# A change to a kernel

A Trainium2 kernel in raw Bass. Each change is traced through the code before it is run; then its result is given, and at the end why.

## The inputs

From the reference program:

~~~python
D_MODEL = 1024
BATCH = 1
SEQ = 256
DEPTH = 1
MEM_LEN = 256
NSA_HEAD_DIM = 64
NSA_WIDTH = D_MODEL // 2
NSA_HEADS = NSA_WIDTH // NSA_HEAD_DIM
NSA_KV_GROUPS = 2
NSA_Q_PER_KV = NSA_HEADS // NSA_KV_GROUPS
CMP_BLOCK = 32
CMP_STRIDE = 16
CMP_HIDDEN = 2 * NSA_HEAD_DIM
SLC_BLOCK = 64
SLC_TOPN = 16
SLC_QBLOCK = 64
WIN = 512
WIN_QBLOCK = 128
FORCE_SCORE = 1e4
HG_DK = 128
HG_DV = HG_DK
HG_HEADS = (D_MODEL - NSA_WIDTH) // HG_DK
HG_CHUNK = 64
XA_HEADS = 4
XA_HEAD_DIM = D_MODEL // XA_HEADS
PEER_HEADS = 8
PEER_NKEYS = 128
PEER_N_EXPERTS = PEER_NKEYS * PEER_NKEYS
PEER_DKEY = 128
PEER_TOPK = 16
PEER_TOKEN_BLOCK = 128
IN_SPLITS = (NSA_WIDTH,) + (NSA_KV_GROUPS * NSA_HEAD_DIM,) * 6 + (NSA_HEADS * 3,) + (HG_HEADS * HG_DK, HG_HEADS * HG_DK, HG_HEADS * HG_DV, HG_HEADS * HG_DV)
IN_COLS = sum(IN_SPLITS)
LN_EPS = 1e-5
NEG_INF = -1e30
DEEPNORM_ALPHA = (2.0 * DEPTH) ** 0.25
DEEPNORM_BETA = (8.0 * DEPTH) ** -0.25
_drawn_inputs = setup_inputs
def setup_inputs(seed: int = 0) -> dict:
    key = jax.random.key(seed)
    ks = jax.random.split(key, 18)
    def nrm(k, shape, scale):
        return jax.random.normal(k, shape, jnp.float32) * scale
    D = D_MODEL
    return {
        'x': nrm(ks[0], (BATCH, SEQ, D), 1.0),
        'mem': nrm(ks[1], (BATCH, MEM_LEN, D), 1.0),
        'w_in': nrm(ks[2], (DEPTH, D, IN_COLS), D ** -0.5),
        'cmp_pos': nrm(ks[3], (DEPTH, 2, CMP_BLOCK, NSA_HEAD_DIM), 0.1),
        'cmp_w1': nrm(ks[4], (DEPTH, 2, CMP_BLOCK * NSA_HEAD_DIM, CMP_HIDDEN), (CMP_BLOCK * NSA_HEAD_DIM) ** -0.5),
        'cmp_w2': nrm(ks[5], (DEPTH, 2, CMP_HIDDEN, NSA_HEAD_DIM), CMP_HIDDEN ** -0.5),
        'hgrn_lb_logits': nrm(ks[6], (DEPTH + 1, HG_HEADS, HG_DK), 0.5),
        'hgrn_norm_w': 1.0 + nrm(ks[7], (DEPTH, HG_HEADS, HG_DV), 0.02),
        'w_out': nrm(ks[8], (DEPTH, D, D), D ** -0.5 * DEEPNORM_BETA),
        'xa_wq': nrm(ks[9], (DEPTH, D, D), D ** -0.5),
        'xa_wkv': nrm(ks[10], (DEPTH, D, 2 * D), D ** -0.5),
        'xa_wo': nrm(ks[11], (DEPTH, D, D), D ** -0.5 * DEEPNORM_BETA),
        'peer_wq': nrm(ks[12], (DEPTH, D, PEER_HEADS * PEER_DKEY), D ** -0.5),
        'peer_subkeys': nrm(ks[13], (DEPTH, PEER_HEADS, 2, PEER_NKEYS, PEER_DKEY // 2), (PEER_DKEY // 2) ** -0.5),
        'peer_down': nrm(ks[14], (DEPTH, PEER_N_EXPERTS, D), D ** -0.5),
        'peer_up': nrm(ks[15], (DEPTH, PEER_N_EXPERTS, D), DEEPNORM_BETA),
        'ln_g': 1.0 + nrm(ks[16], (DEPTH, 3, D), 0.02),
        'ln_b': nrm(ks[17], (DEPTH, 3, D), 0.02),
    }
def setup_inputs(seed=0):
    import zlib
    import numpy as np
    out = dict(_drawn_inputs(seed))
    spreads = {}
    factors = {'hgrn_norm_w': 3.239}
    for name, (base, spread) in spreads.items():
        noise = np.random.default_rng([zlib.crc32(name.encode()), seed]).standard_normal(out[name].shape)
        drawn = base * np.exp(spread * noise) if base else spread * noise
        out[name] = jnp.asarray(drawn.astype(out[name].dtype))
    for name, factor in factors.items():
        out[name] = (out[name] * factor).astype(out[name].dtype)
    return out
~~~

## The kernel

This version passes the check below. Parts that the changes do not touch are left out, as marked.

~~~python
import numpy as np
import concourse.bass as bass
import concourse.mybir as mybir
FP32 = mybir.dt.float32
F32R = mybir.dt.float32r
BF16 = mybir.dt.bfloat16
U32 = mybir.dt.uint32
U16 = mybir.dt.uint16
ACT = mybir.ActivationFunctionType
ALU = mybir.AluOpType
AX = mybir.AxisListType
P = 128
D = 1024
S = 256
NT = S // P
KD = D // P
HD = 64
NH = 8
G = 2
REP = NH // G
CB, CS = 32, 16
NC = (S - CB) // CS + 1
HH = 4
XH = 4
PH = 8
TOPK = 16
NK = 128
E_TILES = NK * NK // P
# ... lines 29 to 42 stand in the diff
            else:
                cols = VG if name == "vg" else 512
                per = D // cols
                k = 0
                while k < KD:
                    m = min(per, KD - k)
# ... lines 49 to 52 left out
TILES, AT, USES = plan()
N1 = len(TILES)
# ... lines 55 to 57 left out
HALF = E_TILES // 2
VECTOR_READS = ("wo", "xo")
def consumers():
    count, out = [0, 0], []
    for name, kind, i, k0, m, cols, first, last, use in TILES:
# ... lines 63 to 68 left out
TAKEN, TAKEN_ALL = consumers()
UNITS = [(b, g, t) for b in range(2) for g in range(G) for t in range(NT)]
def order():
    out = []
    n = 0
    def gemm(k):
        nonlocal n
        for _ in range(k):
            out.append(("gemm", n))
            n += 1
    gemm(4)
    out.append(("blocks", 0))
    gemm(AT["hq"] - 4)
    out.append(("hidden", 0))
    gemm(1)
# ... lines 84 to 115 stand in the diff
    def __init__(self, engine, semaphore):
        self.engine, self.semaphore, self.count = engine, semaphore, 0
    def __call__(self, instruction):
        instruction.then_inc(self.semaphore, 1)
        self.count += 1
    def wait(self):
        self.engine.wait_ge(self.semaphore, self.count)
def build(nc, a):
    from contextlib import ExitStack
    ctx = ExitStack()
    with ctx:
# ... lines 127 to 137 left out
        def sem(name):
            return ctx.enter_context(nc.semaphore(name))
# ... lines 140 to 158 left out
        route_s = sb("route_s", [P, PH * NT, 2 * NK], at=score_at)
# ... lines 160 to 189 left out
        o_hi = sb("o_hi", [P, KD, S], F32R)
        o_lo = sb("o_lo", [P, KD, S], F32R)
        ln_gb = sb("ln_gb", [P, 2, D])
        xk_at = place["at"]
        xk = sb("xk", [P, KD, S])
        xT = sb("xT", [P, KD, S], at=xk_at)
        xq_at = place["at"]
        xq = sb("xq", [P, KD, S])
# ... lines 198 to 203 left out
        vg = sb("vg", [P, NT, VG])
# ... lines 205 to 212 left out
        w1 = sb("w1", [P, 2, CB // 2, P])
        x1 = sb("x1", [P, NT, D], at=w1_at)
        xo = sb("xo", [P, NT, D], at=w1_at + 8192)
        w2 = sb("w2", [P, 2, HD])
        pos = sb("pos", [P, 2, CB // 2])
# ... lines 218 to 235 left out
        hq = sb("hq", [P, HH, S])
        oh = sb("oh", [P, NT, 512], at=hq_at)
        QF = sb("QF", [P, HH, S])
        KB = sb("KB", [P, HH, S])
        Fa = sb("Fa", [P, HH * S])
        Fb = sb("Fb", [P, HH * S // 2])
        lb = sb("lb", [P, 8, HH])
        level_mask = sb("level_mask", [P, 8, P], BF16, at=w1_at + 8192)
        att = sb("att", [P, HH, NT, P])
        att_off = sb("att_off", [P, HH, P])
        hv = sb("hv", [P, NT, 512])
        hg = sb("hg", [P, NT, 512])
        norm_w = sb("norm_w", [P, 512])
        stats = sb("stats", [P, NT, 2, 6])
        mv = sb("mv", [P, NT, 2])
# ... lines 251 to 253 left out
        qryT = sb("qryT", [P, PH, S], at=xk_at)
        subk = sb("subk", [P, PH, 2 * NK], at=kv_at)
# ... lines 256 to 258 left out
        rstd2 = sb("rstd2", [P, NT, HH], at=route_at + 256)
        psG = [ps(f"psG{i}", [P, 512]) for i in range(2)]
        psS = ps("psS", [P, 1024])
        psT = ps("psT", [P, 1024])
        psO = ps("psO", [P, 1024])
        psM = psO[:, 512:1024]
        raw_in = [sem(f"raw_in{i}") for i in range(EARLY)]
        table_in = [sem(f"table_in{i}") for i in range(DEPTH)]
        hi_done, lo_done, tile_used = sem("hi_done"), sem("lo_done"), sem("tile_used")
        x_in, mem_in, const_in, comp_in = sem("x_in"), sem("mem_in"), sem("const_in"), sem("comp_in")
        rec_in, xtok_in, subk_in, ln_in = sem("rec_in"), sem("xtok_in"), sem("subk_in"), sem("ln_in")
        shift_in, out_done = sem("shift_in"), sem("out_done")
        mask_in = sem("mask_in")
        split_hi, split_lo = sem("split_hi"), sem("split_lo")
        act_took, dve_took = sem("act_took"), sem("dve_took")
        took = (act_took, dve_took)
        blocks_ready, hidden_done, hidden_out, tanh_done, gelu_ready = (
            sem("blocks_ready"), sem("hidden_done"), sem("hidden_out"), sem("tanh_done"), sem("gelu_ready"))
        cmp_done, cmp_out = sem("cmp_done"), sem("cmp_out")
        s_done, max_done, exp_done, turned, probsT_ready, pv_done, combined = (
            sem("s_done"), sem("max_done"), sem("exp_done"), sem("turned"), sem("probsT_ready"),
            sem("pv_done"), sem("combined"))
        lb_exp, lb_max = sem("lb_exp"), sem("lb_max")
        att_zero, decay_ready, level_done, level_merged, factors_ready = (
            sem("att_zero"), sem("decay_ready"), sem("level_done"), sem("level_merged"), sem("factors_ready"))
        off_ready, read_done, read_out_ready, var_ready, std_ready, rec_ready = (
            sem("off_ready"), sem("read_done"), sem("read_out_ready"), sem("var_ready"), sem("std_ready"),
            sem("rec_ready"))
        turn_done, turn_hi, turn_lo = sem("turn_done"), sem("turn_hi"), sem("turn_lo")
        norm_ready = sem("norm_ready")
        score_done, score_out = sem("score_done"), sem("score_out")
        h_out, routed = sem("h_out"), sem("routed")
        shifted, gate_exp, gate_ready, index_done, index_out = (
            sem("shifted"), sem("gate_exp"), sem("gate_ready"), sem("index_done"), sem("index_out"))
        same_ready, one_ready, gates_done, gated = (
            sem("same_ready"), sem("one_ready"), sem("gates_done"), sem("gated"))
        act_hi, act_lo = sem("act_hi"), sem("act_lo")
        dve_step = sem("dve_step")
        block = ctx.enter_context(nc.Block())
        XU = len(UNITS) + NT
        def unit(u):
            if u < len(UNITS):
                b, g, t = UNITS[u]
                return b, g, t, REP, P * (t + 1)
            if u < XU:
                return 2, 0, u - len(UNITS), NH, NC
# ... lines 305 to 316 stand in the diff
                sp.dma_start(raw[(N1 + i) % DEPTH][:], a[name][j]).then_inc(table_in[i], 16)
            with sp.Fori(0, E_TILES // DEPTH) as it:
                for i in range(DEPTH):
                    table("down", it * DEPTH + i, i, it * DEPTH + (N1 + i - DEPTH + 1))
            with sp.Fori(0, E_TILES // DEPTH) as it:
                for i in range(DEPTH):
                    table("up", it * DEPTH + i, i, it * DEPTH + (N1 + E_TILES + i - DEPTH + 1))
            for t in range(NT):
                sp.wait_ge(norm_ready, 2 * NT + t + 1)
                sp.dma_start(a["out"][t * P:(t + 1) * P, :], x2[:, t, :]).then_inc(out_done, 16)
# ... lines 327 to 342 stand in the diff
                    pool.dma_start(kcp[par * HD:(par + 1) * HD, :, g, 0:S - par],
                                   kvc[g * HD:(g + 1) * HD, :, par:S]).then_inc(shift_in, 16)
# ... lines 345 to 350 stand in the diff
            pool.dma_start(subk[:], a["subk"]).then_inc(subk_in, 16)
            pool.dma_start(iota16[:], a["iota16"]).then_inc(subk_in, 16)
            pool.wait_ge(h_out, E_TILES)
            for i, name in enumerate(("ln_g", "ln_b")):
                pool.dma_start(ln_last[:, i, :], a[name][2:3, :].broadcast_to([P, D])).then_inc(ln_in, 16)
        @block.scalar
        def _(act):
            def split(n):
# ... lines 359 to 361 left out
                act.activation(hi[n % DEPTH][:], raw[n % EARLY][:], ACT.Copy).then_inc(hi_done, 1)
            def split_table(n, i, arrived):
# ... lines 364 to 366 left out
                act.activation(hi[s][:], raw[s][:], ACT.Copy).then_inc(hi_done, 1)
            def take(n):
                name, kind, i, k0, m, cols, first, last, use = TILES[n]
# ... lines 370 to 372 left out
                if kind == "T":
                    src = psG[use % 2][:, 0:S]
                    if name == "hf":
                        act.activation(Fa[:, i * S:(i + 1) * S], src, ACT.Tanh, scale=0.5).then_inc(act_took, 1)
# ... lines 377 to 379 left out
                    dst = {"kc": kvc[:, 0, :], "vc": kvc[:, 1, :], "ks": kT[0][:], "kw": kT[1][:],
# ... lines 381 to 384 left out
                for t in range(NT):
# ... lines 386 to 391 left out
                    elif name == "hg":
                        act.activation(hg[:, t, :], src[:], ACT.Copy)
                        act.activation(hg_t[:, t, :], src[:], ACT.Tanh, scale=0.5).then_inc(act_took, 1)
                    else:
                        act.activation(xv[:, t, i * 512:(i + 1) * 512], src[:], ACT.Copy).then_inc(act_took, 1)
            def exp_unit(u):
# ... lines 398 to 401 left out
                if b == 2:
                    act.activation(probs[:, 0:NH * NC], cmp_s[:, :, :].rearrange("p h n -> p (h n)"), ACT.Exp)\
                        .then_inc(exp_done, 1)
                    return
                scale = HD ** -0.5 if b < 2 else (D // XH) ** -0.5
                for r in range(heads):
                    last = act.activation(probs[:, r * S:r * S + keys], psS[:, r * S:r * S + keys], ACT.Exp,
                                          bias=neg_max[:, u % 2, r:r + 1], scale=scale,
                                          accum_out=row_sum[:, u % 2, r:r + 1])
                last.then_inc(exp_done, 1)
            def take_probsT(u):
# ... lines 413 to 415 left out
                    act.wait_ge(pv_done, u)
                if b == 2:
                    act.activation(probsT[0:NC, 0:NH * P], psT[0:NC, 0:NH * P], ACT.Copy).then_inc(probsT_ready, 1)
# ... lines 419 to 430 stand in the diff
                        split(i + DEPTH)
                    elif i + DEPTH < N1 + AHEAD:
                        split_table(i + DEPTH, i + DEPTH - N1, 16 * ((i + DEPTH - N1) // DEPTH + 1))
                    take(i)
# ... lines 435 to 440 stand in the diff
                    act.wait_ge(hidden_out, 2)
                    act.activation(hy[:], hy[:], ACT.Tanh, scale=(2 / np.pi) ** 0.5).then_inc(tanh_done, 1)
                elif what == "compressed":
                    act.wait_ge(cmp_done, 1)
                    act.activation(kcmp[:], psM[:, 128:128 + NC], ACT.Copy)
                    act.activation(vcmp[:], psM[0:NC, 256:256 + P], ACT.Copy).then_inc(cmp_out, 1)
                elif what == "scores":
# ... lines 448 to 459 stand in the diff
                elif what == "norm":
                    w, t = i
                    act.wait_ge(var_ready, 2 + w * NT + t)
                    act.activation(std[:, t, 0:1], mv[:, t, 1:2], ACT.Sqrt).then_inc(std_ready, 1)
                elif what == "turn":
                    t = i % 2
                    dst = o_hi if i // 2 % 2 == 0 else b_hi
# ... lines 467 to 475 stand in the diff
                               ACT.Gelu).then_inc(h_out, 1)
            def ahead(j, i):
                k = (i + AHEAD) % DEPTH
                split_table(j + (N1 + AHEAD), i + AHEAD, (j + (AHEAD - k)) * (16 // DEPTH) + 16)
            def scale_gates(g, slot, half):
                act.wait_ge(same_ready, g + 1)
                for i in range(4):
                    last = act.activation(one1[slot][:, i, :], same1[slot][:, i, :], ACT.Copy,
                                          scale=gT[:, bass.ds(g * 4 + (i - half * S), 1)])
                last.then_inc(one_ready, 1)
# ... lines 486 to 490 left out
            act.activation(chosen_s[:], chosen_s[:], ACT.Exp).then_inc(gate_exp, 1)
# ... lines 492 to 495 left out
            for q in range(3):
                act.activation((i1T, i2T, gT)[q][:], psO[:, q * S:(q + 1) * S], ACT.Copy).then_inc(index_out, 1)
            for i in range(2, 4):
                activations(HALF + i, i)
                ahead(HALF + i, i)
            scale_gates(0, 0, 0)
# ... lines 502 to 509 stand in the diff
                if not first:
                    act.wait_ge(tile_used, j + (N1 + E_TILES - 3))
                act.activation(a_hi[slot][:], H[:, bass.ds(j, 1), :].rearrange("p a t -> p (a t)"), ACT.Copy)\
# ... lines 513 to 534 left out
        def _(dve):
# ... lines 536 to 600 left out
            def combine(u):
# ... lines 602 to 624 left out
                if b == 3:
                    dve.tensor_tensor(xo[:, t, :].rearrange("p (h d) -> p h d", d=width), src, by, ALU.mult)\
                        .then_inc(combined, 1)
                    return
                dst = o_acc[:, t, g * 256:g * 256 + heads * HD].rearrange("p (h d) -> p h d", d=HD)
                if b == 0:
                    dve.tensor_tensor(dst, src, by, ALU.mult).then_inc(combined, 1)
# ... lines 632 to 635 left out
                dve.tensor_tensor(dst, dst, tmp, ALU.add).then_inc(combined, 1)
            def lower_bound():
                dve.wait_ge(rec_in, 32)
                step(dve.tensor_tensor(lb[:, 4, :], lb[:, 0, :], lb[:, 1, :], ALU.max))
                step.wait()
                dve.tensor_tensor(lb[:, 2:4, :], lb[:, 0:2, :], lb[:, 4, :].unsqueeze(1).broadcast_to([P, 2, HH]),
                                  ALU.subtract).then_inc(lb_max, 1)
                dve.wait_ge(lb_exp, 1)
                step(dve.tensor_tensor(lb[:, 4, :], lb[:, 2, :], lb[:, 3, :], ALU.add))
                step.wait()
                step(dve.reciprocal(lb[:, 5, :], lb[:, 4, :]))
                step.wait()
                step(dve.tensor_tensor(lb[:, 6, :], lb[:, 2, :], lb[:, 5, :], ALU.mult))
                step.wait()
                step(dve.tensor_scalar(lb[:, 5, :], lb[:, 6, :], -0.5, 0.5, ALU.mult, ALU.add))
# ... lines 651 to 661 stand in the diff
                        rest(i + DEPTH)
# ... lines 663 to 669 stand in the diff
                        step(dve.tensor_scalar(gate[:], vg[:, :, 2 * P:VG], 1.0, 0.5, ALU.add, ALU.mult))
                    if i == AT["mk"]:
                        dve.wait_ge(act_took, TAKEN[TILES[AT["hg"]][8] + 1][1])
                        step(dve.tensor_scalar(hg_t[:], hg_t[:], 1.0, 0.5, ALU.add, ALU.mult))
                        step(dve.tensor_tensor(hg[:], hg[:], norm_w[:].unsqueeze(1).broadcast_to([P, NT, 512]),
                                               ALU.mult))
# ... lines 676 to 681 stand in the diff
                        for g in range(G):
                            src = kcp[:, kv, g, :]
                            src = bass.AP(tensor=src.tensor, offset=src.offset,
                                          ap=[list(src.ap[0]), [2, CB // 2], [CS, NC]])
                            last = dve.tensor_tensor(blk[:, kv, :, g * NC:(g + 1) * NC], src,
                                                     pos[:, kv, :].unsqueeze(2).broadcast_to([P, CB // 2, NC]),
                                                     ALU.add)
                    last.then_inc(blocks_ready, 1)
# ... lines 690 to 705 left out
                elif what == "decay":
                    dve.wait_ge(act_took, TAKEN[TILES[AT["hf"] + HH - 1][8]][1])
                    for h in range(HH):
                        step(dve.tensor_scalar(Fa[:, h * S:(h + 1) * S], Fa[:, h * S:(h + 1) * S], lb[:, 5, h:h + 1],
                                               lb[:, 7, h:h + 1], ALU.mult, ALU.add))
                    step.wait()
                    step(dve.tensor_scalar(KB[:].rearrange("p h t -> p (h t)"), Fa[:], -1.0, 1.0, ALU.mult, ALU.add))
# ... lines 713 to 745 stand in the diff
                    o3 = oh[:].rearrange("p t (h e) -> p (t h) e", e=P)
                    step(dve.tensor_tensor(t3, o3, o3, ALU.mult))
                    step.wait()
                    sd = std[:].rearrange("p t h -> p (t h)")
                    step(dve.tensor_reduce(sd, t3, AX.X, ALU.add))
# ... lines 751 to 758 left out
                    dve.tensor_tensor(oh[:], oh[:], hg[:], ALU.mult).then_inc(rec_ready, 1)
                elif what == "turn":
                    t = i % 2
                    dst, rounded = (o_lo, o_hi) if i // 2 % 2 == 0 else (b_lo, b_hi)
# ... lines 763 to 787 left out
                def ahead(i):
                    rest_table(it * 8 + (N1 + AHEAD + i), i + AHEAD)
# ... lines 790 to 857 left out
            def one_hot(g, slot, half, first=False):
                if not first:
                    dve.wait_ge(gates_done, g - 1)
                t = g * 4 - half * S
                dve.tensor_tensor(one2[slot][:], iota[:].unsqueeze(1).broadcast_to([P, 4, NK]),
                                  i2T[:, bass.ds(t, 4)].unsqueeze(2).broadcast_to([P, 4, NK]), ALU.is_equal)
                dve.tensor_tensor(same1[slot][:],
                                  iota[:, half * HALF:(half + 1) * HALF].unsqueeze(1).broadcast_to([P, 4, HALF]),
                                  i1T[:, bass.ds(t, 4)].unsqueeze(2).broadcast_to([P, 4, HALF]), ALU.is_equal)\
                    .then_inc(same_ready, 1)
            def apply_gates(g, slot, half):
                dve.wait_ge(gates_done, g + 1)
                h = H[:, half * HALF:(half + 1) * HALF, bass.ds(g * 4 - half * S, 4)].rearrange("p j t -> p t j")
                dve.tensor_tensor(h, psO[:, slot * 512:slot * 512 + 4 * HALF].rearrange("p (t j) -> p t j", j=HALF),
                                  h, ALU.mult).then_inc(gated, 1)
            dve.wait_ge(index_out, 3)
            one_hot(0, 0, 0, True)
            for i in range(4):
                one_hot(i + 1, (i + 1) % 2, 0, i == 0)
                if i == 0:
                    dve.wait_ge(h_out, HALF)
# ... lines 879 to 888 left out
            def rest_act(j, slot, first=False):
                dve.wait_ge(act_hi, j + 1)
                if not first:
                    dve.wait_ge(tile_used, j + (N1 + E_TILES - 3))
                dve.tensor_tensor(a_lo[slot][:], H[:, bass.ds(j, 1), :].rearrange("p a t -> p (a t)"),
                                  a_hi[slot][:].bitcast(FP32), ALU.subtract).then_inc(act_lo, 1)
            for i in range(4):
                rest_act(i, i, True)
            dve.wait_ge(h_out, E_TILES)
# ... lines 898 to 907 stand in the diff
                apply_gates(g, g % 2, 1)
            with dve.Fori(HALF // 4, E_TILES // 4) as it:
                for i in range(4):
                    j = it * 4 + i
                    rest_act(j, i)
                    rest_table(j + (N1 + E_TILES - 1), i + AHEAD)
            rest_table(N1 + 2 * E_TILES - 1, AHEAD)
            dve.wait_ge(tile_used, N1 + 2 * E_TILES)
# ... lines 916 to 927 left out
        def _(pe):
# ... lines 929 to 931 left out
                return pe.matmul(out, lo_l, hi_r, start=False, stop=stop)
            def gemm(n):
                name, kind, i, k0, m, cols, first, last, use = TILES[n]
# ... lines 935 to 941 stand in the diff
                    for u in range(use, use + (1 if kind == "T" else NT)):
                        if u >= 2:
                            v, count = TAKEN[u - 2]
                            pe.wait_ge(took[v], count)
                s = n % DEPTH
                if kind == "T":
                    wh = hi[s][:].rearrange("p (k c) -> p k c", c=P)
                    wl = lo[n % EARLY][:].rearrange("p (k c) -> p k c", c=P)
                    for k in range(KD):
                        mm = three(psG[use % 2][:, 0:S], wh[:, k, :], wl[:, k, :], act_hi_t[:, k, :],
                                   act_lo_t[:, k, :], k == 0, k == KD - 1)
                else:
                    for t in range(NT):
                        for kk in range(m):
                            cut = slice(kk * cols, (kk + 1) * cols)
                            k = k0 + kk
                            mm = three(psG[(use + t) % 2][:, 0:cols], act_hi_t[:, k, t * P:(t + 1) * P],
                                       act_lo_t[:, k, t * P:(t + 1) * P], hi[s][:, cut], lo[n % EARLY][:, cut],
                                       k == 0, k == KD - 1)
                mm.then_inc(tile_used, 1)
            def scores(u):
                b, g, t, heads, keys = unit(u)
                if u == 0:
                    pe.wait_ge(const_in, 16 * 6)
                    pe.wait_ge(act_took, TAKEN[TILES[AT["vg"]][8] + 1][1])
                if b == 2:
                    pe.wait_ge(cmp_out, 1)
                    pe.wait_ge(exp_done, u)
                    for h in range(NH):
                        at = h // REP * HD
                        col = h // REP * 512 + h % REP * 16
                        mm = pe.matmul(psS[:, col:col + NC], qT[at:at + HD, h % REP, t * P:(t + 1) * P],
# ... lines 974 to 997 left out
            def turn_probs(u):
# ... lines 999 to 1004 left out
                if b == 2:
                    for h in range(NH):
                        mm = pe.transpose(psT[0:NC, h * P:(h + 1) * P], probs[:, h * NC:(h + 1) * NC], ident[:])
                else:
                    kbs = keys // P
                    for r in range(heads):
                        for kb in range(kbs):
                            at = (r * kbs + kb) * P
                            mm = pe.transpose(psT[:, at:at + P], probs[:, r * S + kb * P:r * S + (kb + 1) * P],
                                              ident[:])
                mm.then_inc(turned, 1)
            def values(u):
                b, g, t, heads, keys = unit(u)
                pe.wait_ge(probsT_ready, u + 1)
                if u:
                    pe.wait_ge(combined, u)
                if u == XU:
                    pe.wait_ge(read_out_ready, NT)
                if b == 2:
                    for h in range(NH):
                        gg = h // REP
                        mm = pe.matmul(psO[:, h * HD:(h + 1) * HD], probsT[0:NC, h * P:(h + 1) * P],
                                       vcmp[:, gg * HD:(gg + 1) * HD], start=True, stop=True)
                elif b == 3:
                    for h in range(XH):
                        for kb in range(2):
                            mm = pe.matmul(psO[:, h * 256:(h + 1) * 256],
                                           probsT[:, (h * 2 + kb) * P:(h * 2 + kb + 1) * P],
                                           xv[:, kb, h * 256:(h + 1) * 256], start=kb == 0, stop=kb == 1)
                else:
                    for r in range(REP):
                        for kb in range(t + 1):
                            at = (r * (t + 1) + kb) * P
                            mm = pe.matmul(psO[:, r * HD:(r + 1) * HD], probsT[:, at:at + P],
# ... lines 1039 to 1045 stand in the diff
                elif what == "hidden":
                    pe.wait_ge(blocks_ready, 1)
                    for kv in range(2):
                        for m in range(CB // 2):
                            mm = pe.matmul(psM[:, kv * G * NC:(kv + 1) * G * NC], w1[:, kv, m, :], blk[:, kv, m, :],
                                           start=m == 0, stop=m == CB // 2 - 1)
                    mm.then_inc(hidden_done, 1)
                elif what == "compressed":
# ... lines 1054 to 1057 left out
                    for g in range(G):
                        mm = pe.matmul(psM[0:NC, 256 + g * HD:256 + (g + 1) * HD],
                                       hz[:, (G + g) * NC:(G + g + 1) * NC], w2[:, 1, :], start=True, stop=True)
                    mm.then_inc(cmp_done, 1)
                elif what == "scores":
                    scores(i)
                elif what == "turn_probs":
                    turn_probs(i)
# ... lines 1066 to 1092 stand in the diff
                        out = psO[:, i * 512 + h * P:i * 512 + (h + 1) * P]
                        mm = pe.matmul(out, att[:, h, i, :], hv[:, i, h * P:(h + 1) * P], start=True, stop=i == 0)
# ... lines 1095 to 1104 stand in the diff
                    elif i in (4, 5):
                        pe.wait_ge(combined, XU + i - 3)
                        pe.wait_ge(exp_done, XU + NT)
                        pe.wait_ge(probsT_ready, XU + NT)
                    elif i in (6, 7):
                        pe.wait_ge(norm_ready, i - 3)
                        pe.wait_ge(turn_lo, i - 1)
                    for k in range(KD):
                        if i < 2:
                            src = (o_acc if k < 4 else oh)[:, t, k % 4 * P:(k % 4 + 1) * P]
                        else:
# ... lines 1116 to 1131 stand in the diff
                pe.wait_ge(lo_done, n + 1)
                if not first:
                    pe.wait_ge(h_out, j - 1)
                wh = hi[s][:].rearrange("p (k c) -> p k c", c=P)
                wl = lo[s][:].rearrange("p (k c) -> p k c", c=P)
                for k in range(KD):
                    mm = three(psG[i % 2][:, 0:S], wh[:, k, :], wl[:, k, :], b_hi[:, k, :], b_lo[:, k, :],
                               k == 0, k == KD - 1)
                mm.then_inc(tile_used, 1)
            def gates(g, slot, first=False):
# ... lines 1142 to 1144 left out
                for i in range(4):
                    mm = pe.matmul(psO[:, slot * 512 + i * HALF:slot * 512 + (i + 1) * HALF], one2[slot][:, i, :],
                                   one1[slot][:, i, :], start=True, stop=True)
                mm.then_inc(gates_done, 1)
# ... lines 1149 to 1153 left out
            for i in range(4):
                down(HALF + i, i, False)
                if i == 1:
                    pe.wait_ge(gate_ready, 1)
                    pe.wait_ge(score_out, PH * NT)
                    for q in range(3):
                        for t in range(NT):
                            src = (chosen[:, 0], chosen[:, 1], chosen_s[:])[q]
                            mm = pe.transpose(psO[:, q * S + t * P:q * S + (t + 1) * P],
# ... lines 1163 to 1210 left out
    qa, kc, vc, ks, vs, kw, vw, ga, qb, fb, ib, gb = np.split(w_in, cuts[:-1], axis=1)
# ... lines 1212 to 1216 left out
    for n, (name, kind, i, k0, m, cols, first, last, use) in enumerate(TILES):
# ... lines 1218 to 1247 left out
    subk = np.zeros((P, PH, 2 * NK), np.float32)
# ... lines 1249 to 1274 left out
~~~

## The check

Each version is built for the chip and then run in the instruction-level simulator with its race detector on. The run must end, and the outputs must be finite and agree with the reference within bounds. A version can fail by a data race, a semaphore race, a deadlock, NaN or inf, wrong values, a read of memory that it has not written, or a refusal by the build. The simulator fills memory that was never written with NaN and refuses most reads of bytes that still belong to an earlier tile.

## Change 1, to the kernel above

~~~diff
--- before.py
+++ after.py
@@ -29,14 +29,15 @@
 ALPHA = 2.0 ** 0.25
 EPS = 1e-5
 VG = 2 * P + 3 * NH
-RUNS = [("kc", "T", 1), ("vc", "T", 1), ("ks", "T", 1), ("kw", "T", 1), ("q", "T", 4), ("vg", "R", 1),
-        ("hq", "T", HH), ("hf", "T", HH), ("hv", "R", 1), ("hg", "R", 1),
-        ("mk", "T", KD), ("mv", "R", 2), ("wo", "R", 2), ("xq", "T", KD), ("xo", "R", 2), ("pq", "T", KD)]
+RUNS = [("kc", "T", 0, 1), ("vc", "T", 0, 1), ("ks", "T", 0, 1), ("kw", "T", 0, 1), ("q", "T", 0, 4),
+        ("vg", "R", 0, 1), ("hq", "T", 0, HH), ("hf", "T", 0, HH), ("hv", "R", 0, 1), ("hg", "R", 0, 1),
+        ("mk", "T", 0, KD), ("mv", "R", 0, 1), ("wo", "R", 0, 2), ("mv", "R", 1, 1), ("xq", "T", 0, KD),
+        ("xo", "R", 0, 2), ("pq", "T", 0, KD)]
 def plan():
     tiles, at, use = [], {}, 0
-    for name, kind, count in RUNS:
-        at[name] = len(tiles)
-        for i in range(count):
+    for name, kind, i0, count in RUNS:
+        at.setdefault(name, len(tiles))
+        for i in range(i0, i0 + count):
             if kind == "T":
                 tiles.append((name, kind, i, 0, KD, P, True, True, use))
                 use += 1
@@ -84,32 +85,42 @@
     out.append(("gelu", 0))
     gemm(1)
     out.append(("compressed", 0))
-    for u in range(len(UNITS)):
-        out.append(("scores", u))
-        gemm(2)
+    last = len(UNITS) + NT - 1
+    out.append(("scores", 0))
+    for u in range(last + 1):
+        gemm(2 if u < 2 else 1)
+        if u >= 2:
+            out.append(("level", (u - 2, 0)))
         out.append(("turn_probs", u))
+        if u + 1 < last:
+            out.append(("scores", u + 1))
         gemm(1)
+        if u == 1:
+            assert n == AT["hv"]
+            out.append(("decay", 0))
+        if u >= 2:
+            out.append(("level", (u - 2, 1)))
         out.append(("values", u))
-        if n >= AT["hv"] and ("decay", 0) not in out:
-            out.append(("decay", 0))
-    for u in range(len(UNITS), len(UNITS) + NT):
-        out.append(("scores", u))
-        gemm(1)
-        out.append(("turn_probs", u))
-        gemm(1)
-        out.append(("values", u))
-    for j in range(9):
-        out.append(("level", j))
-        gemm(min(1, AT["wo"] - n))
-    out += [("read_out", 0), ("read_out", 1), ("rms", 0), ("turn", 0), ("turn", 1)]
+        if u + 1 == last:
+            out.append(("scores", last))
+    out += [("level", (8, 0)), ("read_out", 0), ("read_out", 1), ("rms", 0)]
+    gemm(AT["wo"] - n)
+    out += [("turn", 0), ("turn", 1)]
+    gemm(2 * KD // 2)
+    out.append(("norm", (0, 0)))
+    gemm(2)
+    out.append(("norm", (0, 1)))
     gemm(AT["xq"] - n)
-    out += [("norm", (0, 0)), ("norm", (0, 1)), ("turn", 2), ("turn", 3)]
+    out += [("turn", 2), ("turn", 3)]
     gemm(AT["xo"] - n)
-    out += [("scores", 10), ("scores", 11), ("turn_probs", 10), ("values", 10),
+    out += [("scores", 10), ("turn_probs", 10), ("scores", 11), ("values", 10),
             ("turn_probs", 11), ("values", 11), ("turn", 4), ("turn", 5)]
     gemm(AT["pq"] - n)
-    out += [("norm", (1, 0)), ("norm", (1, 1)), ("turn", 6), ("turn", 7)]
-    gemm(N1 - n)
+    out += [("norm", (1, 0)), ("turn", 6), ("norm", (1, 1)), ("turn", 7)]
+    gemm(1)
+    for h in range(PH):
+        gemm(min(1, N1 - n))
+        out.append(("route", h))
     return out
 ORDER = order()
 class Steps:
@@ -305,12 +316,14 @@
             return 3, 0, u - XU, XH, S
         @block.sync
         def _(sp):
-            sp.dma_start(xT[:], a["xT"]).then_inc(x_in, 16)
+            for i in range(2):
+                half = slice(i * KD // 2, (i + 1) * KD // 2)
+                sp.dma_start(xT[:, half, :], a["xT"][:, half, :]).then_inc(x_in, 16)
             for n in range(N1):
                 if n >= EARLY:
                     sp.wait_ge(tile_used, n - EARLY + 1)
                 sp.dma_start(raw[n % EARLY][:], a["w_stream"][n]).then_inc(raw_in[n % EARLY], 16)
-                if n == 3:
+                if n == 16:
                     sp.dma_start(memT[:], a["memT"]).then_inc(mem_in, 16)
             def table(name, j, i, used):
                 sp.wait_ge(tile_used, used)
@@ -327,16 +340,15 @@
             sp.wait_ge(out_done, 16 * NT)
         @block.gpsimd
         def _(pool):
-            for dst, name in ((pos, "pos"), (w1, "w1"), (w2, "w2")):
-                pool.dma_start(dst[:], a[name]).then_inc(comp_in, 16)
             for dst, name in ((ident, "ident"), (identb, "identb"), (iota, "iota"), (causal, "causal"),
                               (cmp_mask, "cmp_mask"), (cmp_any, "cmp_any")):
                 pool.dma_start(dst[:], a[name]).then_inc(const_in, 16)
             pool.dma_start(lb[:, 0:2, :], a["lb"]).then_inc(rec_in, 16)
             pool.dma_start(norm_w[:], a["norm_w"].broadcast_to([P, 512])).then_inc(rec_in, 16)
-            for i, name in enumerate(("ln_g", "ln_b")):
-                pool.dma_start(ln_gb[:, i, :], a[name][0:1, :].broadcast_to([P, D])).then_inc(ln_in, 16)
             pool.memset(att[:], 0.0).then_inc(att_zero, 1)
+            pool.wait_ge(lo_done, 3)
+            for dst, name in ((pos, "pos"), (w1, "w1"), (w2, "w2")):
+                pool.dma_start(dst[:], a[name]).then_inc(comp_in, 16)
             pool.wait_ge(act_took, 2)
             for g in range(G):
                 for par in range(2):
@@ -345,6 +357,8 @@
             pool.wait_ge(hidden_done, 1)
             pool.dma_start(level_mask[:], a["level_mask"]).then_inc(mask_in, 16)
             pool.dma_start(x_tok[:], a["x_tok"]).then_inc(xtok_in, 16)
+            for i, name in enumerate(("ln_g", "ln_b")):
+                pool.dma_start(ln_gb[:, i, :], a[name][0:1, :].broadcast_to([P, D])).then_inc(ln_in, 16)
             pool.wait_ge(norm_ready, NT)
             for i, name in enumerate(("ln_g", "ln_b")):
                 pool.dma_start(ln_gb[:, i, :], a[name][1:2, :].broadcast_to([P, D])).then_inc(ln_in, 16)
@@ -419,12 +433,12 @@
                 else:
                     w = heads * P * (keys // P)
                     act.activation(probsT[:, 0:w], psT[:, 0:w], ACT.Copy).then_inc(probsT_ready, 1)
-            act.wait_ge(x_in, 16)
-            act.activation(o_hi[:], xT[:], ACT.Copy).then_inc(split_hi, 1)
+            for i in range(2):
+                half = slice(i * KD // 2, (i + 1) * KD // 2)
+                act.wait_ge(x_in, 16 * (i + 1))
+                act.activation(o_hi[:, half, :], xT[:, half, :], ACT.Copy).then_inc(split_hi, 1)
             for n in range(DEPTH):
                 split(n)
-            act.wait_ge(lb_max, 1)
-            act.activation(lb[:, 2:4, :], lb[:, 2:4, :], ACT.Exp).then_inc(lb_exp, 1)
             for what, i in ORDER:
                 if what == "gemm":
                     if i + DEPTH < N1:
@@ -435,6 +449,9 @@
                     if i == AT["hq"]:
                         act.wait_ge(mem_in, 16)
                         act.activation(b_hi[:], memT[:], ACT.Copy).then_inc(split_hi, 1)
+                elif what == "blocks":
+                    act.wait_ge(lb_max, 1)
+                    act.activation(lb[:, 2:4, :], lb[:, 2:4, :], ACT.Exp).then_inc(lb_exp, 1)
                 elif what == "gelu":
                     act.wait_ge(hidden_done, 1)
                     act.activation(hx[:], psM[:, 0:2 * G * NC], ACT.Copy).then_inc(hidden_out, 1)
@@ -448,12 +465,18 @@
                     exp_unit(i)
                 elif what == "turn_probs":
                     take_probsT(i)
-                elif what == "level" and i == 8:
-                    act.wait_ge(level_done, 9)
-                    act.activation(att_off[:], psS[:, 0:HH * P], ACT.Copy).then_inc(off_ready, 1)
+                elif what == "level" and i[0] == 8:
+                    act.wait_ge(level_done, 17)
+                    act.activation(att_off[:], psM, ACT.Copy).then_inc(off_ready, 1)
                 elif what == "read_out":
                     act.wait_ge(read_done, i + 1)
                     act.activation(oh[:, i, :], psO[:, i * 512:(i + 1) * 512], ACT.Copy).then_inc(read_out_ready, 1)
+                elif what == "route":
+                    for u in range(i * NT, (i + 1) * NT):
+                        act.wait_ge(score_done, u + 1)
+                        act.activation(route_s[:, u % NT * PH + i, :],
+                                       (psO, psS)[u % 4 // 2][:, u % 2 * 512:u % 2 * 512 + S], ACT.Copy)\
+                            .then_inc(score_out, 1)
                 elif what == "rms":
                     act.wait_ge(var_ready, 1)
                     act.activation(std[:], std[:], ACT.Sqrt).then_inc(std_ready, 1)
@@ -467,9 +490,6 @@
                     act.wait_ge(turn_done, i + 1)
                     act.activation(dst[:, :, t * P:(t + 1) * P],
                                    (psS, psT)[t][:].rearrange("p (k c) -> p k c", c=P), ACT.Copy).then_inc(turn_hi, 1)
-            for u in range(PH * NT):
-                act.wait_ge(score_done, u + 1)
-                act.activation(route_s[:, u, :], (psO, psS)[u % 4 // 2][:, u % 2 * 512:u % 2 * 512 + S], ACT.Copy).then_inc(score_out, 1)
             def activations(j, i):
                 act.wait_ge(tile_used, j + (N1 + 1))
                 act.activation(H[:, bass.ds(j, 1), :].rearrange("p a t -> p (a t)"), psG[i % 2][:, 0:S],
@@ -502,8 +522,8 @@
             with act.Fori(HALF // 4 + 1, E_TILES // 4) as it:
                 for i in range(4):
                     activations(it * 4 + i, i)
+                    ahead(it * 4 + i, i)
                     scale_gates(it * 4 + (i + 1 - HALF - 4), (i + 1) % 2, 0)
-                    ahead(it * 4 + i, i)
             for g in range(S // 4 - 3, S // 4 + 1):
                 scale_gates(g, g % 2, int(g == S // 4))
             def round_act(j, slot, first=False):
@@ -651,11 +671,13 @@
                 step.wait()
                 step(dve.tensor_tensor(lb[:, 7, :], lb[:, 6, :], lb[:, 5, :], ALU.add))
                 step.wait()
-            dve.wait_ge(split_hi, 1)
-            dve.tensor_tensor(o_lo[:], xT[:], o_hi[:].bitcast(FP32), ALU.subtract).then_inc(split_lo, 1)
+            for i in range(2):
+                half = slice(i * KD // 2, (i + 1) * KD // 2)
+                dve.wait_ge(split_hi, i + 1)
+                dve.tensor_tensor(o_lo[:, half, :], xT[:, half, :], o_hi[:, half, :].bitcast(FP32), ALU.subtract)\
+                    .then_inc(split_lo, 1)
             for n in range(DEPTH):
                 rest(n)
-            lower_bound()
             for what, i in ORDER:
                 if what == "gemm":
                     if i + DEPTH < N1 + AHEAD:
@@ -663,7 +685,7 @@
                     if TILES[i][0] in VECTOR_READS:
                         add_residual(i)
                     if i == AT["hq"]:
-                        dve.wait_ge(split_hi, 2)
+                        dve.wait_ge(split_hi, 3)
                         dve.tensor_tensor(b_lo[:], memT[:], b_hi[:].bitcast(FP32), ALU.subtract)\
                             .then_inc(split_lo, 1)
                         dve.wait_ge(act_took, TAKEN[TILES[AT["vg"]][8] + 1][1])
@@ -676,6 +698,7 @@
                         step.wait()
                         step(dve.tensor_tensor(hg[:], hg[:], hg_t[:], ALU.mult))
                 elif what == "blocks":
+                    lower_bound()
                     dve.wait_ge(shift_in, 16 * 4)
                     dve.wait_ge(comp_in, 48)
                     for kv in range(2):
@@ -713,33 +736,31 @@
                     dve.tensor_tensor(QF[:].rearrange("p h t -> p (h t)"), Fa[:],
                                       hq[:].rearrange("p h t -> p (h t)"), ALU.mult).then_inc(decay_ready, 1)
                     step.wait()
-                elif what == "level":
-                    if 1 <= i <= 7:
-                        L = 1 << (i - 1)
+                elif what == "level" and i[0] < 8:
+                    j, t = i
+                    dve.wait_ge(level_done, 2 * j + t + 1)
+                    if j == 0:
+                        dve.wait_ge(att_zero, 1)
+                        dve.wait_ge(mask_in, 16)
+                    else:
+                        dve.wait_ge(level_merged, 2 * j + t - 1)
+                    dve.copy_predicated(att[:, :, t, :],
+                                        level_mask[:, j, :].bitcast(U16).unsqueeze(1).broadcast_to([P, HH, P]),
+                                        psM.rearrange("p (n t) -> p n t", t=P)).then_inc(level_merged, 1)
+                    if t == 1 and j >= 1:
+                        L = 1 << (j - 1)
                         n = HH * S // (2 * L)
-                        F, F2 = (Fa, Fb) if i % 2 else (Fb, Fa)
+                        F, F2 = (Fa, Fb) if j % 2 else (Fb, Fa)
                         fe = F[:, 0:2 * n].rearrange("p (n b) -> p n b", b=2)
-                        dve.wait_ge(level_done, i + 1)
-                        if i == 1:
+                        if j == 1:
                             dve.wait_ge(decay_ready, 1)
+                        else:
+                            dve.wait_ge(factors_ready, j - 1)
                         q2 = QF[:].rearrange("p h t -> p (h t)").rearrange("p (n b l) -> p n b l", b=2, l=L)[:, :, 1, :]
                         k2 = KB[:].rearrange("p h t -> p (h t)").rearrange("p (n b l) -> p n b l", b=2, l=L)[:, :, 0, :]
                         dve.tensor_tensor(q2, q2, fe[:, :, 0].unsqueeze(2).broadcast_to([P, n, L]), ALU.mult)
                         dve.tensor_tensor(k2, k2, fe[:, :, 1].unsqueeze(2).broadcast_to([P, n, L]), ALU.mult)
                         dve.tensor_tensor(F2[:, 0:n], fe[:, :, 0], fe[:, :, 1], ALU.mult).then_inc(factors_ready, 1)
-                    if i <= 7:
-                        dve.wait_ge(level_done, i + 1)
-                        if i == 0:
-                            dve.wait_ge(att_zero, 1)
-                            dve.wait_ge(mask_in, 16)
-                        else:
-                            dve.wait_ge(level_merged, i)
-                        X = (psS, psT)[i % 2]
-                        dve.copy_predicated(att[:].rearrange("p h b t -> p (h b) t"),
-                                            level_mask[:, i, :].bitcast(U16).unsqueeze(1).broadcast_to([P, HH * NT, P]),
-                                            X[:].rearrange("p (n t) -> p n t", t=P)).then_inc(level_merged, 1)
-                        if 1 <= i <= 7:
-                            dve.wait_ge(factors_ready, i)
                 elif what == "rms":
                     dve.wait_ge(read_out_ready, NT)
                     t3 = probs[:].rearrange("p (n e) -> p n e", e=P)
@@ -898,10 +919,10 @@
             with dve.Fori(1, HALF // 4) as it:
                 for i in range(4):
                     j = it * 4 + i
+                    one_hot(j + (HALF - 3), (i + 1) % 2, 1)
+                    apply_gates(j + (HALF - 4), i % 2, 1)
                     rest_act(j, i)
                     rest_table(j + (N1 + E_TILES - 1), i + AHEAD)
-                    one_hot(j + (HALF - 3), (i + 1) % 2, 1)
-                    apply_gates(j + (HALF - 4), i % 2, 1)
             for g in range(S // 2 - 4, S // 2):
                 if g + 1 < S // 2:
                     one_hot(g + 1, (g + 1) % 2, 1)
@@ -935,7 +956,7 @@
                 act_hi_t, act_lo_t = (b_hi, b_lo) if name in ("mk", "mv", "xq", "pq") else (o_hi, o_lo)
                 pe.wait_ge(lo_done, n + 1)
                 if name == "mk" and i == 0:
-                    pe.wait_ge(split_lo, 2)
+                    pe.wait_ge(split_lo, 3)
                 if name in ("wo", "xq", "xo", "pq") and i == 0 and k0 == 0:
                     pe.wait_ge(turn_lo, 2 * (1 + ("wo", "xq", "xo", "pq").index(name)))
                 if first:
@@ -1039,7 +1060,7 @@
                                            vg[:, kb, b * P + g * HD:b * P + (g + 1) * HD],
                                            start=kb == 0, stop=kb == t)
                 mm.then_inc(pv_done, 1)
-            pe.wait_ge(split_lo, 1)
+            pe.wait_ge(split_lo, 2)
             for what, i in ORDER:
                 if what == "gemm":
                     gemm(i)
@@ -1066,27 +1087,24 @@
                 elif what == "values":
                     values(i)
                 elif what == "level":
-                    if i == 0:
+                    j, t = i
+                    if j == 0 and t == 0:
                         pe.wait_ge(decay_ready, 1)
-                        pe.wait_ge(exp_done, XU)
-                        pe.wait_ge(probsT_ready, XU)
-                    if i >= 2:
-                        pe.wait_ge(factors_ready, i - 1)
-                        pe.wait_ge(level_merged, i - 1)
-                    X = (psS, psT)[i % 2]
-                    if i == 8:
-                        for h in range(HH):
-                            mm = pe.matmul(X[:, h * P:(h + 1) * P], KB[:, h, 0:P], QF[:, h, P:S], start=True, stop=True)
+                        pe.wait_ge(cmp_out, 1)
                     else:
-                        q = hq if i == 0 else QF
-                        for h in range(HH):
-                            for t in range(NT):
-                                at = (h * NT + t) * P
-                                mm = pe.matmul(X[:, at:at + P], KB[:, h, t * P:(t + 1) * P],
-                                               q[:, h, t * P:(t + 1) * P], start=True, stop=True)
+                        pe.wait_ge(level_merged, 2 * j + t)
+                    if j >= 2:
+                        pe.wait_ge(factors_ready, j - 1)
+                    for h in range(HH):
+                        if j == 8:
+                            mm = pe.matmul(psM[:, h * P:(h + 1) * P], KB[:, h, 0:P], QF[:, h, P:S],
+                                           start=True, stop=True)
+                        else:
+                            mm = pe.matmul(psM[:, h * P:(h + 1) * P], KB[:, h, t * P:(t + 1) * P],
+                                           (hq if j == 0 else QF)[:, h, t * P:(t + 1) * P], start=True, stop=True)
                     mm.then_inc(level_done, 1)
                 elif what == "read_out":
-                    pe.wait_ge(level_merged, 8)
+                    pe.wait_ge(level_merged, 16)
                     pe.wait_ge(off_ready, 1)
                     pe.wait_ge(combined, XU)
                     for h in range(HH):
@@ -1095,10 +1113,24 @@
                         if i == 1:
                             mm = pe.matmul(out, att_off[:, h, :], hv[:, 0, h * P:(h + 1) * P], start=False, stop=True)
                     mm.then_inc(read_done, 1)
+                elif what == "route":
+                    if i == 0:
+                        pe.wait_ge(subk_in, 32)
+                        pe.wait_ge(combined, XU + NT)
+                    pe.wait_ge(act_took, TAKEN[TILES[AT["pq"] + i][8]][1])
+                    for u in range(i * NT, (i + 1) * NT):
+                        if u >= 4:
+                            pe.wait_ge(score_out, u - 3)
+                        t = u % NT
+                        pe.matmul((psO, psS)[u % 4 // 2][:, u % 2 * 512:u % 2 * 512 + S],
+                                  qryT[:, i, t * P:(t + 1) * P], subk[:, i, :], start=True, stop=True)\
+                            .then_inc(score_done, 1)
                 elif what == "turn":
                     t = i % 2
                     if i == 0:
                         pe.wait_ge(rec_ready, 1)
+                        pe.wait_ge(exp_done, XU)
+                        pe.wait_ge(probsT_ready, XU)
                     elif i in (2, 3):
                         pe.wait_ge(norm_ready, i - 1)
                         pe.wait_ge(turn_lo, i - 1)
@@ -1116,16 +1148,6 @@
                             src = (x1, xo, x2)[i // 2 - 1][:, t, k * P:(k + 1) * P]
                         mm = pe.transpose((psS, psT)[t][:, k * P:(k + 1) * P], src, ident[:])
                     mm.then_inc(turn_done, 1)
-            pe.wait_ge(subk_in, 32)
-            pe.wait_ge(act_took, TAKEN_ALL[0])
-            pe.wait_ge(combined, XU + NT)
-            for u in range(PH * NT):
-                t, h = u // PH, u % PH
-                if u >= 4:
-                    pe.wait_ge(score_out, u - 3)
-                mm = pe.matmul((psO, psS)[u % 4 // 2][:, u % 2 * 512:u % 2 * 512 + S], qryT[:, h, t * P:(t + 1) * P], subk[:, h, :],
-                               start=True, stop=True)
-                mm.then_inc(score_done, 1)
             def down(j, i, first):
                 n = j + N1
                 s = (N1 + i) % DEPTH
~~~

### Trace

1. Hunks in order.
 - `RUNS`/`plan`: adds a start index, and splits `mv` into two runs around `wo`.
 - `order`: interleaves `level` (now `(j, t)`) with the attention units, moves `decay`, `norm` and `turn`, and adds `route`.
 - `sp`: loads xT as two DMAs on `x_in`; memT now follows n == 16.
 - `pool`: pos/w1/w2 come after `lo_done` 3, and ln_gb after x_tok.
 - `act`: o_hi by halves, lb exp under `blocks`, `level` 8 read from psM, `route` evacuation, `ahead` before `scale_gates`.
 - `dve`: o_lo by halves, `lower_bound` in `blocks`, per-t merges, gates before `rest_act`.
 - `pe`: split_lo targets 2 and 3, levels in psM, `route`, turn 0 waits.

2. Tile counts. 512 columns gives per = 2, so 4 tiles per R index; VG = 280 gives per = 3, so 3 tiles. Starts: q 4, vg 8, hq 11, hf 15, hv 19, hg 23, mk 27, mv0 35, wo 39, mv1 47, xq 51, xo 59, pq 67; N1 = 75. `at.setdefault` keeps mv at 35.

3. Order by hand.
 - Before the units n = 13. u = 0 runs 2 + 1 gemms (16) and u = 1 runs 2 + 1 (19), so `assert n == AT["hv"]` holds.
 - u = 2 to 9 add 16, giving 35. mv0 takes n to 39; `gemm(2 * KD // 2)` is 8, giving 47; 2 and 2 give 51.
 - The pq part: one gemm gives 68, seven more give 75, and the eighth route adds none. Route h follows pq tile h. The count closes.

4. Does mv1 read memory columns already overwritten? It reads b_hi/b_lo; wo reads o_hi, filled by turns 0 and 1. Turns 2 and 3 write b_hi only after `turn_done`, behind mv1 in PE order, and matmuls complete in order. No overwrite.

5. Level semaphores. PE at (0,1) waits `level_merged` 1, at (3,0) 6, at (7,1) 15, at (8,0) 16. DVE at (3,0) waits `level_done` 7 and `level_merged` 5, which covers the last merge of t = 0. ACT waits `level_done` 17, which is 16 + 1. Factor updates run at t == 1 after `level_done` 2j+2, so both PE readers of QF/KB are past; level 8 waits `factors_ready` 7. All counts agree.

6. PSUM for levels. psM is psO[:, 512:1024], a bank of its own. For b < 3, `values` writes columns 0:256, or 0:512 for b == 2, in the other bank. The earlier psM reader, the compressed evacuation, is closed by `pe.wait_ge(cmp_out, 1)`. `read_out` 1 overwrites psM after `off_ready` 1. In copy_predicated att, mask and psM views are all [P, 4, 128], with one PSUM input.

7. The removed `exp_done` XU and `probsT_ready` XU waits guarded psS/psT; levels no longer touch those. Turn 0, the next writer, now carries both.

8. Pipelined scores. `scores` u+1 now comes before `values` u. `neg_max` and `row_sum` use u % 2, and u = 9 is held until after `values` 8. The psS waits for b < 2 and the ACT waits at the top of `exp_unit` are left out. The b == 2 branch shows `pe.wait_ge(exp_done, u)`. Nothing printed gives a fault.

9. Does memT after n == 16 hang? ACT stops at gemm 11 on `mem_in`, after `take(11)`. SP needs tile_used 17 - EARLY. PE can still finish tile 12 (split at gemm 8, psG freed by vg), reaching 13; EARLY = 4 would suffice. EARLY's value is left out. Low risk.

10. `lower_bound` in `blocks`: DVE raises `lb_max`, ACT in its own `blocks` raises `lb_exp`, and rec_in was loaded early. shift_in needs `lo_done` 3 and `act_took` 2, both earlier. There is no cycle.

11. Route. u = 2h + t; ACT writes `route_s[:, u % NT * PH + i, :]`, index t*PH + h as before. Banks recycle after four, with `score_out` u-3. psS was freed by the `turn_lo` 8 wait of pq, and psO by `combined` XU + NT. DVE's waits on score_out are left out; a per-unit wait would now meet a different order, but that cannot be judged. PE's order in the gate/up loop is left out too, so the moved `apply_gates` stays open.

12. The xT load. SP issues `sp.dma_start(xT[:, half, :], ...).then_inc(x_in, 16)` twice with nothing between. ACT does `act.wait_ge(x_in, 16 * (i + 1))`. Trip 0 waits 16 while both DMAs may be in flight; trip 1 waits 32. Can 16 be made of increments from both? Each DMA spans 128 partitions, so k = 16: sixteen engines each post +1. With half 0 at 12 and half 1 at 4 the value is 16, and the wait passes with half 0 incomplete.

13. Does issue on one SP queue close it? The Trainium skill's DMA page says completion is not FIFO per issuing engine, and that two in-flight DMAs sharing one semaphore let a first wait be filled by the second's early engine completions; it asks for one semaphore per in-flight slot. Nothing else orders ACT's read of xT[:, 0:4, :] behind half 0: no other printed wait stands before it.

14. Do the other shared semaphores do this? Of those whose waits are printed, const_in is waited at 96, comp_in at 48, rec_in at 32, shift_in at 64, subk_in at 32 and out_done at 16 * NT: all full totals. raw_in and table_in have one per slot. The old x_in had one DMA. The partial wait is new with this change.

15. Remaining halves: split_hi reaches 1, 2, then 3 for memT; split_lo reaches 2, then 3; all waits are renumbered to match. Each comes from one in-order engine, so they hold.

16. Weighing. The level, route and turn rewrites hold on the printed lines. The first weak point met is the `x_in` wait of 16, which either half's increments can help satisfy, at the very start of the run. A race detector that follows increments should name this a semaphore race; the unread xT bytes are its consequence. Doubt remains whether the detector treats DMAs of one queue as ordered. The forecast is a semaphore race.

Verdict before the run: it fails with a semaphore race (chance of passing: 32 in 100).

### Result

The version failed with a semaphore race.

~~~text
SemaphoreRace: Activation (I-456) waits for semaphore $115 x_in >= 16, which can be met by SP (I-176) (incremented it to 16) and also by SP (I-177) (incremented it to 32): on hardware the wait may pass after either.
~~~

## Trying a fix

Steps 12 and 13 found this: the Activation wait for `x_in >= 16` is trip 0, I-176 is the load of half 0 (to 16) and I-177 that of half 1 (to 32). Each half needs its own semaphore, which keeps both loads in flight.

~~~diff
--- before.py
+++ after.py
@@ -277,5 +277,6 @@
         table_in = [sem(f"table_in{i}") for i in range(DEPTH)]
         hi_done, lo_done, tile_used = sem("hi_done"), sem("lo_done"), sem("tile_used")
-        x_in, mem_in, const_in, comp_in = sem("x_in"), sem("mem_in"), sem("const_in"), sem("comp_in")
+        x_in = [sem(f"x_in{i}") for i in range(2)]
+        mem_in, const_in, comp_in = sem("mem_in"), sem("const_in"), sem("comp_in")
         rec_in, xtok_in, subk_in, ln_in = sem("rec_in"), sem("xtok_in"), sem("subk_in"), sem("ln_in")
         shift_in, out_done = sem("shift_in"), sem("out_done")
@@ -319,5 +320,5 @@
             for i in range(2):
                 half = slice(i * KD // 2, (i + 1) * KD // 2)
-                sp.dma_start(xT[:, half, :], a["xT"][:, half, :]).then_inc(x_in, 16)
+                sp.dma_start(xT[:, half, :], a["xT"][:, half, :]).then_inc(x_in[i], 16)
             for n in range(N1):
                 if n >= EARLY:
@@ -436,5 +437,5 @@
             for i in range(2):
                 half = slice(i * KD // 2, (i + 1) * KD // 2)
-                act.wait_ge(x_in, 16 * (i + 1))
+                act.wait_ge(x_in[i], 16)
                 act.activation(o_hi[:, half, :], xT[:, half, :], ACT.Copy).then_inc(split_hi, 1)
             for n in range(DEPTH):
~~~

Each `x_in[i]` now gets 16 from one DMA alone, so a wait of 16 is met only by its own half. One more semaphore is allocated; from $115, about 61 printed ones follow, well under 256. The other printed partial counts come from one in-order engine. The remaining risk is a fault that the early stop hid, likely in left-out waits such as those on `score_out`, whose order of units changed. Chance of passing: 70 in 100.

The patched version passed the check.

The pass confirms that a semaphore per half cures the fault. The patched version was not run on a chip. Both loads stay in flight and the halves remain; the patch gives up only one more semaphore. "The other printed partial counts come from one in-order engine" is false: `16 * ((i + DEPTH - N1) // DEPTH + 1)` counts DMAs on `table_in`. Those reload a slot after `sp.wait_ge(tile_used, used)`. The `score_out` remark was a guess at left-out lines.

## Why change 1 failed

While two DMAs that raise one semaphore are both in flight, a count below their combined total does not show that a given one of them has landed. The rule comes from the race detector's message and from the Trainium skill's DMA page. Before the change a single DMA raised the semaphore, and the wait asked for its full total.

The result could be wrong on a chip: the skill page reports stale partitions observed on trn2 in this pattern, and here ACT could round unlanded xT into `o_hi`.

The trace in hindsight. The forecast was right, by the true cause. Steps 12 and 13 decided it and hold. Recounted: the tile starts to N1 = 75, the order through 35, 39, 47 and 51, and `level_done` 17 all agree.

Step 8 rested on left-out psS and `exp_unit` waits, step 9 on EARLY's unprinted value, and step 11 on DVE's unseen `score_out` waits. The patched version passes with these lines unchanged, which settles them for the simulator only. Step 16's doubt, whether the detector orders DMAs of one queue, is settled: it does not let queue order protect this wait.

To carry over. When one DMA is split into several on the same semaphore, check every wait below the combined total. Such a wait is safe when each DMA that it does not count is ordered after the wait, or after the increments that it does count. Otherwise give each piece its own semaphore, or wait for the combined total.
